# Retimed head-output split in the attention phase, and new times and DMA queues for the residual and seven-part operand loads in the last FFN product

A Trainium2 kernel in Tile, reviewed for correctness before it was run.

## The reference

~~~python
import math
import jax, jax.numpy as jnp
from jax import lax
import numpy as np
D_MODEL = 2048
BATCH = 1
SEQ = 512
DEPTH = 1
N_MIXERS = 2
N_HEADS = 16
HEAD_DIM = 128
N_KV_GROUPS = 4
HEADS_PER_GROUP = N_HEADS // N_KV_GROUPS
CMP_BLOCK = 32
CMP_STRIDE = 16
CMP_HIDDEN = 2 * HEAD_DIM
SEL_BLOCK = 64
SEL_TOPK = 16
WINDOW = 512
Q_BLOCK = 128
N_GATES = 3
KV_WIDTH = N_KV_GROUPS * HEAD_DIM
NSA_IN_COLS = N_HEADS * HEAD_DIM + 6 * KV_WIDTH + N_GATES * N_HEADS
REL_BUCKETS = 32
REL_MAX_DIST = 128
SSM_GROUP = 16
SSM_GROUPS = D_MODEL // SSM_GROUP
SSM_STATE = 64
D_FF = ((8 * D_MODEL + 2) // 3 + 255) // 256 * 256
N_NSA_LAYERS = (DEPTH + N_MIXERS - 1) // N_MIXERS
N_S5_LAYERS = DEPTH // N_MIXERS
RMS_EPS = 1e-6
NEG_INF = -1e30
FORCE_SCORE = 1e9
kernel_name = "nsa_s5_interleaved_hybrid"
def rmsnorm(x, g):
    x32 = x.astype(jnp.float32)
    y = x32 * lax.rsqrt(jnp.mean(x32 * x32, axis=-1, keepdims=True) + RMS_EPS)
    return (y * g.astype(jnp.float32)).astype(x.dtype)
def rel_bucket(dist):
    n = jnp.maximum(dist, 0)
    max_exact = REL_BUCKETS // 2
    large = max_exact + (jnp.log(jnp.maximum(n, 1).astype(jnp.float32) / max_exact)
                         / math.log(REL_MAX_DIST / max_exact)
                         * (REL_BUCKETS - max_exact)).astype(jnp.int32)
    large = jnp.minimum(large, REL_BUCKETS - 1)
    return jnp.where(n < max_exact, n, large)
def masked_softmax(s, mask):
    s = jnp.where(mask, s.astype(jnp.float32), NEG_INF)
    p = jax.nn.softmax(s, axis=-1)
    return jnp.where(mask, p, 0.0)
def nsa_mixer(h, rel_bias, w_in, w_out, pos_k, w1_k, w2_k, pos_v, w1_v, w2_v):
    Bsz, S, _ = h.shape
    G, HPG, DH = N_KV_GROUPS, HEADS_PER_GROUP, HEAD_DIM
    proj = h @ w_in
    qe = N_HEADS * DH
    bounds = [qe + i * KV_WIDTH for i in range(7)]
    q, kc, vc, ks, vs, kw, vw, gl = jnp.split(proj, bounds, axis=-1)
    q = q.reshape(Bsz, S, G, HPG, DH) * (DH ** -0.5)
    kc, vc, ks, vs, kw, vw = [a.reshape(Bsz, S, G, DH) for a in (kc, vc, ks, vs, kw, vw)]
    gates = jax.nn.sigmoid(gl.astype(jnp.float32)).astype(h.dtype).reshape(Bsz, S, N_GATES, G, HPG)
    t = jnp.arange(S, dtype=jnp.int32)
    n_cmp = (S - CMP_BLOCK) // CMP_STRIDE + 1
    starts = jnp.arange(n_cmp, dtype=jnp.int32) * CMP_STRIDE
    gidx = starts[:, None] + jnp.arange(CMP_BLOCK, dtype=jnp.int32)[None, :]
    def compress(kv, pos, w1, w2):
        blk = kv[:, gidx] + pos[None, None, :, None, :]
        blk = jnp.moveaxis(blk, 3, 2).reshape(Bsz, n_cmp, G, CMP_BLOCK * DH)
        return jax.nn.gelu(blk @ w1) @ w2
    kcc = compress(kc, pos_k, w1_k, w2_k)
    vcc = compress(vc, pos_v, w1_v, w2_v)
    dist_c = t[:, None] - (starts + CMP_BLOCK - 1)[None, :]
    mask_c = dist_c >= 0
    bias_c = rel_bias[rel_bucket(dist_c)].transpose(2, 0, 1).reshape(G, HPG, S, n_cmp)
    s_c = jnp.einsum('btghd,bcgd->bghtc', q, kcc).astype(jnp.float32) + bias_c
    p_c = masked_softmax(s_c, mask_c)
    o_c = jnp.einsum('bghtc,bcgd->btghd', p_c.astype(vcc.dtype), vcc)
    imp = p_c.sum(axis=2)
    n_sel = S // SEL_BLOCK
    ratio = SEL_BLOCK // CMP_STRIDE
    lo = CMP_BLOCK // CMP_STRIDE - 1
    count = ratio + lo
    right = max(0, (count - 1) + ratio * n_sel - lo - n_cmp)
    imp_pad = jnp.pad(imp, ((0, 0), (0, 0), (0, 0), (lo, right)))
    imp_slc = sum(imp_pad[..., k:k + ratio * n_sel:ratio] for k in range(count))
    j = jnp.arange(n_sel, dtype=jnp.int32)
    t_blk = t // SEL_BLOCK
    forced = (j[None, :] == 0) | (j[None, :] == t_blk[:, None]) | (j[None, :] == t_blk[:, None] - 1)
    causal_blk = (j * SEL_BLOCK)[None, :] <= t[:, None]
    score = jnp.where(forced, FORCE_SCORE, imp_slc)
    score = jnp.where(causal_blk, score, NEG_INF)
    k_top = min(SEL_TOPK, n_sel)
    _, sel_idx = lax.top_k(score, k_top)
    ks_blocks = ks.reshape(Bsz, n_sel, SEL_BLOCK, G, DH).transpose(0, 3, 1, 2, 4)
    vs_blocks = vs.reshape(Bsz, n_sel, SEL_BLOCK, G, DH).transpose(0, 3, 1, 2, 4)
    nq = S // Q_BLOCK
    q_chunks = q.reshape(Bsz, nq, Q_BLOCK, G, HPG, DH).transpose(1, 0, 2, 3, 4, 5)
    idx_chunks = sel_idx.reshape(Bsz, G, nq, Q_BLOCK, k_top).transpose(2, 0, 1, 3, 4)
    t0s = jnp.arange(nq, dtype=jnp.int32) * Q_BLOCK
    table_g = rel_bias.T.reshape(G, HPG, REL_BUCKETS)
    bi = jnp.arange(Bsz)[:, None, None, None]
    gi = jnp.arange(G)[None, :, None, None]
    gi5 = jnp.arange(G)[None, :, None, None, None]
    hi5 = jnp.arange(HPG)[None, None, :, None, None]
    in_blk = jnp.arange(SEL_BLOCK, dtype=jnp.int32)
    def sel_chunk(args):
        qc, ic, t0 = args
        kg = ks_blocks[bi, gi, ic].reshape(Bsz, G, Q_BLOCK, k_top * SEL_BLOCK, DH)
        vg = vs_blocks[bi, gi, ic].reshape(Bsz, G, Q_BLOCK, k_top * SEL_BLOCK, DH)
        kpos = (ic[..., None] * SEL_BLOCK + in_blk).reshape(Bsz, G, Q_BLOCK, k_top * SEL_BLOCK)
        tq = t0 + jnp.arange(Q_BLOCK, dtype=jnp.int32)
        dist = tq[None, None, :, None] - kpos
        bias = table_g[gi5, hi5, rel_bucket(dist)[:, :, None]]
        s = jnp.einsum('bqghd,bgqkd->bghqk', qc, kg).astype(jnp.float32) + bias
        p = masked_softmax(s, (dist >= 0)[:, :, None])
        return jnp.einsum('bghqk,bgqkd->bqghd', p.astype(vg.dtype), vg)
    o_s = lax.map(sel_chunk, (q_chunks, idx_chunks, t0s))
    o_s = o_s.transpose(1, 0, 2, 3, 4, 5).reshape(Bsz, S, G, HPG, DH)
    nb = S // Q_BLOCK
    n_band = WINDOW // Q_BLOCK
    def band(kv):
        padded = jnp.pad(kv, ((0, 0), (WINDOW, 0), (0, 0), (0, 0))).reshape(Bsz, nb + n_band, Q_BLOCK, G, DH)
        return jnp.concatenate([padded[:, i:i + nb] for i in range(n_band + 1)], axis=2)
    kwb, vwb = band(kw), band(vw)
    qi = jnp.arange(Q_BLOCK, dtype=jnp.int32)
    ki = jnp.arange((n_band + 1) * Q_BLOCK, dtype=jnp.int32)
    dist_w = qi[:, None] + WINDOW - ki[None, :]
    key_abs = jnp.arange(nb, dtype=jnp.int32)[:, None] * Q_BLOCK - WINDOW + ki[None, :]
    mask_w = ((dist_w >= 0) & (dist_w < WINDOW))[None] & (key_abs >= 0)[:, None, :]
    bias_w = rel_bias[rel_bucket(dist_w)].transpose(2, 0, 1).reshape(G, HPG, Q_BLOCK, -1)
    qw = q.reshape(Bsz, nb, Q_BLOCK, G, HPG, DH)
    s_w = jnp.einsum('bjqghd,bjkgd->bjghqk', qw, kwb).astype(jnp.float32) + bias_w
    p_w = masked_softmax(s_w, mask_w[:, None, None])
    o_w = jnp.einsum('bjghqk,bjkgd->bjqghd', p_w.astype(vwb.dtype), vwb).reshape(Bsz, S, G, HPG, DH)
    o = (gates[:, :, 0, :, :, None] * o_c + gates[:, :, 1, :, :, None] * o_s
         + gates[:, :, 2, :, :, None] * o_w)
    return o.reshape(Bsz, S, N_HEADS * DH) @ w_out
def s5_mixer(h, A_re, A_im, log_dt, B_re, B_im, C_re, C_im, D_skip, w_glu):
    Bsz, S, D = h.shape
    f32 = jnp.float32
    A_re, A_im, log_dt = A_re.astype(f32), A_im.astype(f32), log_dt.astype(f32)
    B_re, B_im, C_re, C_im = B_re.astype(f32), B_im.astype(f32), C_re.astype(f32), C_im.astype(f32)
    u = h.astype(f32).reshape(Bsz, S, SSM_GROUPS, SSM_GROUP)
    dt = jnp.exp(log_dt)[:, None]
    decay = jnp.exp(A_re * dt)
    ab_re = decay * jnp.cos(A_im * dt)
    ab_im = decay * jnp.sin(A_im * dt)
    pr, pi_ = ab_re - 1.0, ab_im
    den = A_re * A_re + A_im * A_im
    cf_re = (pr * A_re + pi_ * A_im) / den
    cf_im = (pi_ * A_re - pr * A_im) / den
    bb_re = cf_re[..., None] * B_re - cf_im[..., None] * B_im
    bb_im = cf_re[..., None] * B_im + cf_im[..., None] * B_re
    bu_re = jnp.einsum('bsgc,gnc->bsgn', u, bb_re)
    bu_im = jnp.einsum('bsgc,gnc->bsgn', u, bb_im)
    a_re = jnp.broadcast_to(ab_re, bu_re.shape)
    a_im = jnp.broadcast_to(ab_im, bu_im.shape)
    def combine(e1, e2):
        a1r, a1i, b1r, b1i = e1
        a2r, a2i, b2r, b2i = e2
        return (a1r * a2r - a1i * a2i, a1r * a2i + a1i * a2r,
                a2r * b1r - a2i * b1i + b2r, a2r * b1i + a2i * b1r + b2i)
    _, _, x_re, x_im = lax.associative_scan(combine, (a_re, a_im, bu_re, bu_im), axis=1)
    y = (jnp.einsum('bsgn,gcn->bsgc', x_re, C_re) - jnp.einsum('bsgn,gcn->bsgc', x_im, C_im)
         + D_skip.astype(f32).reshape(SSM_GROUPS, SSM_GROUP) * u)
    y = jax.nn.gelu(y).reshape(Bsz, S, D).astype(h.dtype)
    z = y @ w_glu
    return z[..., :D] * jax.nn.sigmoid(z[..., D:])
def swiglu(h, w_in, w_out):
    z = h @ w_in
    a, b = z[..., :D_FF], z[..., D_FF:]
    return (jax.nn.silu(a) * b) @ w_out
def setup_inputs(seed: int = 0) -> dict:
    key = jax.random.key(seed)
    ks = jax.random.split(key, 32)
    def nrm(k, shape, scale):
        return jax.random.normal(k, shape, jnp.float32) * scale
    D, H, DH, G, N, C = D_MODEL, N_HEADS, HEAD_DIM, SSM_GROUPS, SSM_STATE, SSM_GROUP
    n_idx = jnp.arange(N, dtype=jnp.float32)
    return {
        "x": nrm(ks[0], (BATCH, SEQ, D), 1.0),
        "rel_bias": nrm(ks[1], (REL_BUCKETS, H), 0.2),
        "mix_norm_g": 1.0 + nrm(ks[2], (DEPTH, D), 0.02),
        "ffn_norm_g": 1.0 + nrm(ks[3], (DEPTH, D), 0.02),
        "final_norm_g": 1.0 + nrm(ks[4], (D,), 0.02),
        "nsa_w_in": nrm(ks[5], (N_NSA_LAYERS, D, NSA_IN_COLS), D ** -0.5),
        "nsa_w_out": nrm(ks[6], (N_NSA_LAYERS, H * DH, D), (H * DH) ** -0.5),
        "cmp_pos_k": nrm(ks[7], (N_NSA_LAYERS, CMP_BLOCK, DH), 0.1),
        "cmp_w1_k": nrm(ks[8], (N_NSA_LAYERS, CMP_BLOCK * DH, CMP_HIDDEN), (CMP_BLOCK * DH) ** -0.5),
        "cmp_w2_k": nrm(ks[9], (N_NSA_LAYERS, CMP_HIDDEN, DH), CMP_HIDDEN ** -0.5),
        "cmp_pos_v": nrm(ks[10], (N_NSA_LAYERS, CMP_BLOCK, DH), 0.1),
        "cmp_w1_v": nrm(ks[11], (N_NSA_LAYERS, CMP_BLOCK * DH, CMP_HIDDEN), (CMP_BLOCK * DH) ** -0.5),
        "cmp_w2_v": nrm(ks[12], (N_NSA_LAYERS, CMP_HIDDEN, DH), CMP_HIDDEN ** -0.5),
        "s5_A_re": -0.5 + nrm(ks[13], (N_S5_LAYERS, G, N), 0.01),
        "s5_A_im": math.pi * n_idx + nrm(ks[14], (N_S5_LAYERS, G, N), 0.01),
        "s5_log_dt": jax.random.uniform(ks[15], (N_S5_LAYERS, G), jnp.float32,
                                        math.log(1e-3), math.log(1e-1)),
        "s5_B_re": nrm(ks[16], (N_S5_LAYERS, G, N, C), (2 * C) ** -0.5),
        "s5_B_im": nrm(ks[17], (N_S5_LAYERS, G, N, C), (2 * C) ** -0.5),
        "s5_C_re": nrm(ks[18], (N_S5_LAYERS, G, C, N), (2 * N) ** -0.5),
        "s5_C_im": nrm(ks[19], (N_S5_LAYERS, G, C, N), (2 * N) ** -0.5),
        "s5_D": nrm(ks[20], (N_S5_LAYERS, D), 1.0),
        "s5_w_glu": nrm(ks[21], (N_S5_LAYERS, D, 2 * D), D ** -0.5),
        "ffn_w_in": nrm(ks[22], (DEPTH, D, 2 * D_FF), D ** -0.5),
        "ffn_w_out": nrm(ks[23], (DEPTH, D_FF, D), D_FF ** -0.5),
    }
def reference(x, rel_bias, mix_norm_g, ffn_norm_g, final_norm_g, nsa_w_in, nsa_w_out,
              cmp_pos_k, cmp_w1_k, cmp_w2_k, cmp_pos_v, cmp_w1_v, cmp_w2_v,
              s5_A_re, s5_A_im, s5_log_dt, s5_B_re, s5_B_im, s5_C_re, s5_C_im, s5_D, s5_w_glu,
              ffn_w_in, ffn_w_out):
    h = x
    for i in range(DEPTH):
        hn = rmsnorm(h, mix_norm_g[i])
        li = i // N_MIXERS
        if i % N_MIXERS == 0:
            h = h + nsa_mixer(hn, rel_bias, nsa_w_in[li], nsa_w_out[li],
                              cmp_pos_k[li], cmp_w1_k[li], cmp_w2_k[li],
                              cmp_pos_v[li], cmp_w1_v[li], cmp_w2_v[li])
        else:
            h = h + s5_mixer(hn, s5_A_re[li], s5_A_im[li], s5_log_dt[li], s5_B_re[li], s5_B_im[li],
                             s5_C_re[li], s5_C_im[li], s5_D[li], s5_w_glu[li])
        h = h + swiglu(rmsnorm(h, ffn_norm_g[i]), ffn_w_in[i], ffn_w_out[i])
    return rmsnorm(h, final_norm_g)
_drawn_inputs = setup_inputs
def setup_inputs(seed=0):
    import zlib
    import numpy as np
    out = dict(_drawn_inputs(seed))
    spreads = {}
    factors = {'mix_norm_g': 8.0,
     'ffn_norm_g': 4.072,
     'final_norm_g': 8.207,
     'cmp_pos_k': 8.0,
     'cmp_pos_v': 8.0}
    for name, (base, spread) in spreads.items():
        noise = np.random.default_rng([zlib.crc32(name.encode()), seed]).standard_normal(out[name].shape)
        drawn = base * np.exp(spread * noise) if base else spread * noise
        out[name] = __import__('jax').numpy.asarray(drawn.astype(out[name].dtype))
    for name, factor in factors.items():
        out[name] = (out[name] * factor).astype(out[name].dtype)
    return out
~~~

## The kernel before

This version passed the check below.

Parts that the change does not touch are left out, as marked.

~~~python
import math
from contextlib import ExitStack
import numpy as np
import concourse.bass as bass
import concourse.tile as tile
from concourse import mybir
from concourse._compat import with_exitstack
from concourse.masks import make_identity
F32 = mybir.dt.float32
F32R = mybir.dt.float32r
I32 = mybir.dt.int32
AF = mybir.ActivationFunctionType
OP = mybir.AluOpType
AX = mybir.AxisListType
PSUM = bass.MemoryType.PSUM
DRAM = bass.MemoryType.DRAM
S, D, H, DH, G, HPG = 512, 2048, 16, 128, 4, 4
NT, KC = S // 128, D // 128
WIN, DFF = 5168, 5632
NCMP, NB, MAXD = 31, 32, 128
EPS, NEG, SCALE = 1e-6, -1e30, DH ** -0.5
UL, CL = 640, 62
C_KC, C_VC, C_KS, C_VS, C_KW, C_VW, C_GL = (2048 + 512 * i for i in range(7))
RAW, CONV = 3, 4
N_SPILL = 6
BARE = 1
NF = DFF // 128
N_PLAIN = 3
N_TAIL = 4
KEPT = (3, 8, 13, 16, 18)
SEVEN = [KEPT + x for x in ((6, 11), (6, 11, 0, 1, 2, 4)) + 2 * ((6, 11, 0, 1, 2, 4, 5, 7),)]
ORDER = [tuple(range(22)),
# ... lines 33 to 35 left out
TP_GAP, HN_GAP = 40, 48
RESYNC = 14
SPREAD = UL
# ... lines 39 to 51 left out
class Weights:
    def __init__(self, nc, raw, conv, specs):
# ... lines 54 to 56 left out
        self.at, self.off = 0, {}
        self.queue, self.late = nc.sync, None
    def load(self):
        i = self.nd
        self.nd += 1
        nk, ncol, parts = self.specs[i]
        t = self.raw.tile([128, 1024], F32, name="raw")
# ... lines 64 to 67 left out
    def split(self):
# ... lines 69 to 73 left out
        else:
            c0 = self.off.get(i, self.at)
            hi = self.conv.tile([128, 1088], F32R, name="whi")[:, c0:]
            lo = self.conv.tile([128, 1088], F32R, name="wlo")[:, c0:]
# ... lines 78 to 90 left out
    def lows(self, after, upto=-1):
        while self.late and (self.late[0][1] > after or self.late[0][0] <= upto):
            self.late.pop(0)[2]()
    def ahead(self, n):
# ... lines 95 to 149 left out
def nsa_block(ctx: ExitStack, tc: tile.TileContext, x, rel_bias, mix_g, ffn_g, fin_g, w_in, w_out,
              pos_k, w1k, w2k, pos_v, w1v, w2v, f_in, f_out, onehot, out):
    nc = tc.nc
    mm, act, dve, pool = nc.tensor.matmul, nc.scalar.activation, nc.vector, nc.gpsimd
    ctx.enter_context(tc.manual_schedule())
    const = ctx.enter_context(tc.tile_pool(name="const", bufs=1))
    smallp = ctx.enter_context(tc.tile_pool(name="smallp", bufs=3))
    rawp = ctx.enter_context(tc.tile_pool(name="rawp", bufs=RAW))
    convp = ctx.enter_context(tc.tile_pool(name="convp", bufs=CONV))
    dram = ctx.enter_context(tc.tile_pool(name="dram", bufs=1, space=DRAM))
    front, early = ctx.enter_context(ExitStack()), ctx.enter_context(ExitStack())
    hnp = front.enter_context(tc.tile_pool(name="hnp", bufs=1))
    psx = ctx.enter_context(tc.tile_pool(name="psx", bufs=2, space=PSUM))
    specs, specs2, marks, off = granules(w_in, w1k, w1v, w_out, f_in, f_out)
    W = Weights(nc, rawp, convp, specs)
    W.at, W.off = 48, off
    ident = const.tile([128, 128], F32, name="ident")
    make_identity(nc, ident)
    pool.memset(hnp.tile([128, HN_GAP], F32, name="hn_gap"), 0.0)
    hn_h, hn_l = hn_t = [hnp.tile([128, KC, S], F32R, name=f"hn_{x}") for x in "hl"]
    d_t = dram.tile([H, UL], F32, name="d_t")
    d_u = dram.tile([128, H * UL], F32, name="d_u")
    d_c = dram.tile([H, 16 * CL], F32, name="d_c")
    d_o = dram.tile([12, 128, S], F32, name="d_o")
    d_h = dram.tile([S, 256 * N_SPILL], F32, name="d_h")
    d_p = [dram.tile([128, 8, 32 * (NT - k)], F32, name=f"d_p{k}") for k in range(NT)]
    d_pc = dram.tile([128, 128], F32, name="d_pc")
    d_r = dram.tile([NT, 128, D], F32, name="d_r")
    d_a = dram.tile([NF // 2, 128, 2 * S], F32, name="d_a")
    d_s = dram.tile([NF // 2, 2, 128, 1792], F32, name="d_s")
    def tok(t):
        return slice(128 * t, 128 * (t + 1))
    warm = const.tile([128, 1], F32, name="warm")
    epsc = const.tile([128, 1], F32, name="epsc")
    dve.memset(epsc, EPS)
    def rstd_steps(ss, y):
        a = smallp.tile([128, 1], F32, name="ms")
        b = smallp.tile([128, 1], F32, name="nt")
# ... lines 188 to 199 left out
    def rstd(ss):
        y = smallp.tile([128, 1], F32, name="rs")
        run(rstd_steps(ss, y))
        return y
    def scaled(src, y, gb, dst):
        for j in range(4):
            c = slice(512 * j, 512 * (j + 1))
            dve.scalar_tensor_tensor(dst[:, c], src[:, c], y, gb[:, c], op0=OP.mult, op1=OP.mult)
    def transposed(xn, js, tiles):
        ps = []
        for j, p in zip(js, tiles):
            p = p.rearrange("p (k c) -> p k c", k=4)
            for i in range(4):
                k = 4 * j + i
                nc.tensor.transpose(p[:, i], xn[:, 128 * k:128 * (k + 1)], ident)
            ps.append((slice(4 * j, 4 * j + 4), p))
        return ps
    def his(ps, t, to=None):
        for k, p in ps:
            act((to or (hn_h, hn_l))[0][:, k, tok(t)], p, AF.Copy)
    def los(ps, t, between=iter(()), to=None):
        h, l = to or (hn_h, hn_l)
        for k, p in ps:
            dve.tensor_tensor(l[:, k, tok(t)], p, h[:, k, tok(t)].bitcast(F32), op=OP.subtract)
            next(between, None)
            next(between, None)
    def turned(xn, js, t):
        ps = transposed(xn, js, [ps3.tile([128, 512], F32, name="pp") for _ in js])
# ... lines 228 to 233 left out
    def ws(ps, gi, g, c0=0, c1=S, start=None, end=None, of=None):
        for u in range(2):
            cs = slice(128 * u, 128 * (u + 1))
            if end and gi == 3 and u:
                W.ahead(3)
            for k in range(4):
                kk = 4 * gi + k
                st = (kk == 0) if start is None else (start and kk == 0)
                three(ps[u][:, c0:c1], g[0][:, k, cs], g[1][:, k, cs],
                      *(x[:, kk, c0:c1] for x in of or (hn_h, hn_l)), st, kk == KC - 1)
                if end and gi == 3 and k == 3:
                    end(u)
# ... lines 246 to 257 left out
    keep = mixer.enter_context(tc.tile_pool(name="keep", bufs=1))
    qp = mixer.enter_context(tc.tile_pool(name="qp", bufs=3))
    gates = keep.tile([128, NT, H, 3], F32, name="gates")
    biasc = keep.tile([128, H, 55], F32, name="biasc")
    ybc = keep.tile([128, S], F32, name="ybc")
    ssq = keep.tile([128, NT, 2], F32, name="ssq")
    ymul, yneg, ytmp = (keep.tile([128, NT], F32, name=n) for n in ("ymul", "yneg", "ytmp"))
    kcc_h = keep.tile([128, G, 32], F32R, name="kcc_h")
    kcc_l = keep.tile([128, G, 32], F32R, name="kcc_l")
    vcc = keep.tile([96, G, 128], F32R, name="vcc")
    KK, VV, Q = {}, {}, {}
    def kv_tiles(p, i):
        KK[i] = tuple(p.tile([128, 32 + 2 * S], F32R, name=f"k{i}{n}") for n in "hl")
        VV[i] = tuple(p.tile([128, NT, 256], F32R, name=f"v{i}{n}") for n in "hl")
    kv_tiles(keep, 0)
    def normed(p, scale=1.0):
        t = keep.tile([128, S], F32, name="yt", bufs=2)
# ... lines 275 to 289 left out
    def q_out(ps, h0):
        def end(u):
            Q[h0 + u] = tuple(qp.tile([128, S], F32R, name=f"q{n}") for n in "hl")
            split_from(normed(ps[u], SCALE), Q[h0 + u][0], Q[h0 + u][1])
        return end
    with ExitStack() as st1:
        ps1 = st1.enter_context(tc.tile_pool(name="ps1", bufs=2, space=PSUM))
        turns = iter(range(1000))
        def proj_tiles(n=2):
            return [(ps1 if next(turns) % 4 > 1 else psx).tile([128, 512], F32, name="proj") for _ in range(n)]
        c0p = st1.enter_context(tc.tile_pool(name="c0p", bufs=1))
        posT = c0p.tile([128, 2, 32], F32, name="posT")
        pos = c0p.tile([32, 2, 128], F32, name="pos")
        tab = c0p.tile([H, UL + 16 * CL], F32, name="tab")
        with ExitStack() as st0:
            xp = st0.enter_context(tc.tile_pool(name="xp", bufs=1))
            xt = [xp.tile([128, D], F32, name=f"x{t}") for t in range(NT)]
            junk = xp.tile([128, 1024], F32, name="junk")
            g16 = xp.tile([KC, 128], F32, name="g16")
            gcol = xp.tile([128, KC], F32, name="gcol")
            relt = xp.tile([NB + 1, H], F32, name="relt")
            oh = xp.tile([NB + 1, UL], F32R, name="oh")
            ohr = xp.tile([NB + 1, UL], F32, name="ohr")
            rel_hl = [xp.tile([NB + 1, H], F32R, name=f"rel_{n}") for n in "hl"]
            ones = xp.tile([128, 128], F32R, name="ones")
            diag_hl = [xp.tile([128, NT, 128], F32R, name=f"diag_{n}") for n in "hl"]
            diag = xp.tile([128, NT, 128], F32, name="diag")
            pool.dma_start(g16, mix_g.rearrange("o (k p) -> (o k) p", p=128))
            pool.dma_start(relt[:NB, :], rel_bias)
            pool.dma_start(ohr, onehot)
            for q in range(4):
                for t in range(NT):
                    eng = nc.scalar if q < 2 and t % 2 else nc.sync
                    eng.dma_start(xt[t][:, 512 * q:512 * (q + 1)], x[tok(t), 512 * q:512 * (q + 1)])
                if q < 2:
                    W.load()
                if q == 0:
                    W.queue = nc.scalar
                    W.load()
                    W.queue = nc.sync
                    act(warm, epsc, AF.Sqrt)
            pool.dma_start(pos[:, 0], pos_k)
            pool.dma_start(pos[:, 1], pos_v)
            dve.memset(hn_h[:, KC - 1].bitcast(F32), 1.0)
            dve.memset(relt[NB:NB + 1, :], NEG)
# ... lines 335 to 337 left out
            def bank(shape):
                return ps1.tile(shape, F32, name=next(names))
# ... lines 340 to 373 left out
            def spare(shape):
                return ps1.tile(shape, F32, name="proj")
# ... lines 376 to 380 left out
            split_from(relt, *rel_hl)
            pool.tensor_copy(oh, ohr)
            ps = [bank([128, S]) for _ in range(4)]
            for t in range(NT):
# ... lines 385 to 441 left out
            W.ahead(2)
            pool.dma_start(d_t, tab[:, :UL])
            pool.dma_start(d_c, tab[:, UL:])
            for a in range(8):
                pool.dma_start(biasc[16 * a:16 * a + 16],
                               bass.AP(tensor=d_c.tensor, offset=d_c.offset + 7 - a,
                                       ap=[[CL, 16], [16 * CL, H], [1, 55]]))
            def spread_steps():
                for c0 in range(0, H * UL, SPREAD):
                    nc.sync.dma_start(d_u[:, c0:c0 + SPREAD], bass.AP(tensor=d_t.tensor, offset=d_t.offset + c0,
                                                                      ap=[[0, 128], [1, SPREAD]]))
                    yield
            spread = spread_steps()
        cp = st1.enter_context(tc.tile_pool(name="cp", bufs=1))
        cp.tile([128, 32], F32, name="blk_gap")
        blk_h = cp.tile([128, 32, G, 32], F32R, name="blk_h")
        blk_l = cp.tile([128, 32, G, 32], F32R, name="blk_l")
        kvT = cp.tile([128, G, S], F32, name="kvT")
        w2 = cp.tile([128, 2, 2, 128], F32, name="w2")
        hidT = cp.tile([128, 2, 128], F32, name="hidT")
        for i, w in enumerate((w2k, w2v)):
            pool.dma_start(w2[:, i], w.rearrange("(k p) c -> p k c", p=128))
        dve.memset(blk_h[:, :, :, NCMP:].bitcast(F32), 0.0)
        dve.memset(blk_l[:, :, :, NCMP:].bitcast(F32), 0.0)
        def kv_out(ps, g0):
            return lambda u: dve.tensor_tensor(kvT[:, g0 + u], ps[u], ybc, op=OP.mult)
        def build_blk(i, g):
            f = cp.tile([128, 32, NCMP], F32, name="blkf", bufs=2)
# ... lines 470 to 481 left out
        def gelu(ps):
            h = cp.tile([128, 256], F32, name="hid")
            t = cp.tile([128, 256], F32, name="hidt")
# ... lines 485 to 492 left out
        def hid_T(h):
            p = ps1.tile([128, 2, 128], F32, name="tr")
# ... lines 495 to 510 left out
        ps, hk = proj_tiles(), ps1.tile([128, 256], F32, name="mlp")
# ... lines 512 to 525 left out
        ps, hv = proj_tiles(4), ps1.tile([128, 256], F32, name="mlp")
        ge = cp.tile([128, NT, 3, H], F32, name="ge")
        for i in range(8):
# ... lines 529 to 538 left out
            if i == 1:
                p = ps1.tile([128, 128], F32, name="tr")
# ... lines 541 to 550 left out
        rowm = cp.tile([128, 1], F32, name="rowm")
        pool.memset(rowm, 1.0)
        pool.affine_select(out=rowm, in_=rowm, pattern=[[0, 1]], base=-(32 - 1), channel_multiplier=1,
                           compare_op=OP.is_ge, fill=0.0)
        dve.tensor_scalar(gates[:, 0, :, 0], gates[:, 0, :, 0], rowm, None, op0=OP.mult)
# ... lines 556 to 567 left out
        p = ps1.tile([96, G, 128], F32, name="tr")
# ... lines 569 to 574 left out
    with ExitStack() as st2:
        ap_ = st2.enter_context(tc.tile_pool(name="ap", bufs=1))
        ps2 = st2.enter_context(tc.tile_pool(name="ps2", bufs=1, space=PSUM))
        psy = st2.enter_context(tc.tile_pool(name="psy", bufs=2, space=PSUM))
        sc = ps2.tile([128, 3, 512], F32, name="s").rearrange("p a c -> p (a c)")
        TB, HS = {}, {}
        def load_bias(h):
            if h < H:
                TB[h] = ap_.tile([128, S], F32, name="tb", bufs=2)
                pool.dma_start(TB[h], bass.AP(tensor=d_u.tensor, offset=d_u.offset + h * UL + 127,
                                              ap=[[H * UL - 1, 128], [1, S]]))
        load_bias(0)
        load_bias(1)
        PB = [ap_.tile([128, 32 + 2 * S], F32, name=f"p{i}") for i in range(2)]
        for p in PB:
            pool.memset(p[:, NCMP:32], 0.0)
        T = [ap_.tile([128, 8 + (k == 0), 32 * (NT - k)], F32, name=f"turned{k}") for k in range(NT)]
        PT = [ap_.tile([128, 4, 2, 32 * (NT - k)], F32, name=f"pt{k}") for k in range(NT)]
        PC = ap_.tile([96, S], F32, name="pc")
        kv_tiles(ap_, 1)
        pairs = iter(range(1000))
        def proj2():
            p = (psx, psy)[next(pairs) % 2]
            return [p.tile([128, 512], F32, name="proj") for _ in range(2)]
# ... lines 599 to 620 left out
                        if i == 3 and t % 2 and k == 3:
                            b = t // 2
                            for c in (2 * b, 2 * b + 1):
                                v_out(ps[b][:, c % 2], c, VV[g % 2][0][:, c], VV[g % 2][1][:, c])
                        if k % 2:
                            yield
        N_BACK = 11
        BACK = [10.5, 12, 13.5, 17.2, 19, 21, 25.5, 27, 38, 41, 44]
        SPLIT = [18.6, 21.2, 24.5, 27.5, 31, 37, 40.5, 44, 50, 54, 58]
        def reload_o(e):
            nc.sync.dma_start(hn_l[:, e].bitcast(F32), d_o[e])
        def back_hi(e):
            act(hn_h[:, e], hn_l[:, e].bitcast(F32), AF.Copy)
        def back_lo(e):
            dve.tensor_tensor(hn_l[:, e], hn_l[:, e].bitcast(F32), hn_h[:, e].bitcast(F32), op=OP.subtract)
        def partial(*cbs):
            pss = [[p.rearrange("p (t c) -> p t c", t=2) for p in proj2()] for _ in cbs]
            st = []
            for i in range(3):
                for cb, ps in zip(cbs, pss):
                    c = slice(256 * cb, 256 * (cb + 1))
                    w = W.take()
                    for t in range(NT):
                        if i == 2 and t == 2:
                            W.ahead(3)
                        for k in range(4):
# ... lines 647 to 649 left out
                            if h == 11 and t % 2:
                                b = t // 2
                                if cb == BARE:
                                    o = keep.tile([128, S], F32, name="yt", bufs=2).rearrange(
                                        "p (t c) -> p t c", t=2)
                                    dve.tensor_copy(o, ps[b])
                                else:
                                    o = st[b]
                                    dve.tensor_tensor(o, o, ps[b], op=OP.add)
                                pool.dma_start(d_h[256 * b:256 * (b + 1), c].rearrange("(t p) c -> p t c", p=128), o)
                            if k % 2:
                                yield
                        if i == 1 and t < 2 and cb != BARE:
                            st.append(ap_.tile([128, 512], F32, name="stage", bufs=2).rearrange(
                                "p (t c) -> p t c", t=2))
                            nc.sync.dma_start(st[t], x[256 * t:256 * (t + 1), c].rearrange("(t p) c -> p t c", p=128))
        def dense():
            yield from qpair(2)
# ... lines 668 to 676 left out
        def scores(h, t):
            g, n = h // HPG, 128 * (t + 1)
            (qh, ql), (kh, kl) = Q[h], KK[g % 2]
            if t == NT - 1:
                ms = ap_.tile([128, 2, NT, 3], F32, name="ms")
# ... lines 682 to 705 left out
        def turn(t):
            for k in range(t, -1, -1):
                src = PB[t % 2][:, 32 + 256 * k if k else 0:32 + 256 * (k + 1)]
                dve.transpose(T[k][:, :, 32 * (t - k):32 * (t - k + 1)], src.rearrange("p (j a) -> p j a", a=32))
            nc.sync.dma_start(d_p[t], T[t][:, t == 0:])
            if t == 0:
                nc.sync.dma_start(d_pc, T[0][:, 0])
        def fetch(k):
            for j in range(4):
                nc.sync.dma_start(PT[k][32 * j:32 * j + 32].rearrange("p i b r -> p i (b r)"),
                                  d_p[k][:, 2 * j:2 * j + 2].rearrange("(i a) b r -> a i (b r)", i=4))
        def fetch_c():
            for n in range(3):
                nc.sync.dma_start(PC[32 * n:32 * n + 32].rearrange("a (i r) -> a i r", i=4),
                                  d_pc.rearrange("(i a) r -> a i r", i=4))
        SEQ = [(None, 3), (None, 2), (0, 1), (1, 1), (0, 0), (1, 0), (-1, 0)]
        R = sc[:, 1280:].rearrange("p (a i r) -> p a i r", a=2, i=4)
        def part_hi(h, i):
            b, kt = SEQ[i]
            n = S - 128 * kt
            t = ap_.tile([128, 1024], F32R, name="pt_hl", bufs=3)
# ... lines 727 to 747 left out
        def values(h, i):
# ... lines 749 to 751 left out
            if i == 1:
                s["o"] = ps2.tile([128, 512], F32, name="o")
# ... lines 754 to 773 left out
        def out_hi(h):
            s = HS[h]
            if h < N_BACK:
                s["st"] = ap_.tile([128, S], F32, name="stage", bufs=2)
# ... lines 778 to 781 left out
            if h < N_BACK:
                nc.sync.dma_start(d_o[h], s["st"])
        def out_lo(h):
            s = HS.pop(h)
            if h >= N_BACK:
                dve.tensor_tensor(s["f"][1], s["o"], s["f"][0].bitcast(F32), op=OP.subtract)
        START = {3: 1.5, 2: 8, 1: 15, 0: 21}
        VALUE = [27.5 - 32, 13.5] + [4.5 + 3.05 * i for i in range(4, 9)]
        HI = [23.2 - 32, 7.9] + [p - 5.4 for p in VALUE[2:]]
        LO = [25.2 - 32, 10.3] + [p - 3.2 for p in VALUE[2:]]
        def steps(h):
# ... lines 793 to 801 left out
                ev.append((VALUE[0] + 33.1, fold, g))
            if h >= 0:
                ev += [(.2, load_bias, h + 2), (2.5, fetch, 0), (2.6, fetch_c)]
                for i in range(1, len(SEQ)):
                    ev += [(HI[i], part_hi, h, i), (LO[i], part_lo, h, i), (VALUE[i], values, h, i)]
                ev.append((VALUE[-1] + .5, whole, h))
                ev += [(VALUE[-1] + 1, out_hi, h), (VALUE[-1] + 2, out_lo, h)]
            for e, (p, q) in enumerate(zip(BACK, SPLIT)):
                for n, f in ((p, reload_o), (q, back_hi), (q + 3.5, back_lo)):
                    if h == (11 if n < 32 else 12):
                        ev.append((n if n < 32 else (n - 32) * 32 / (6 * N_SPILL), f, e))
            return sorted(ev, key=lambda e: e[0])
        W.queue, W.late = pool, []
        for h in range(-1, H):
            share = 32 if h < 12 else 6 * N_SPILL
            ev = steps(h)
            for n in range(share):
# ... lines 819 to 827 left out
        W.lows(0)
        W.queue, W.late = nc.sync, None
    mixer.close()
    n2_hl = hn_t
    resid = ctx.enter_context(ExitStack())
    accp = resid.enter_context(tc.tile_pool(name="accp", bufs=1))
    ps3 = early.enter_context(tc.tile_pool(name="ps3", bufs=4, space=PSUM))
    acc = accp.tile([128, NT, D], F32, name="acc")
    spill = 256 * N_SPILL
    nc.sync.dma_start(acc[:, :, spill:], x[:, spill:].rearrange("(t p) c -> p t c", p=128))
    def load_sum(t, eng=nc.sync):
        eng.dma_start(acc[:, t, :spill], d_h[tok(t)])
    load_sum(0, pool)
    def add(t, cb, p):
        a = acc[:, t, 512 * cb:512 * (cb + 1)]
        dve.tensor_tensor(a, a, p, op=OP.add)
    def tokmajor(po, w, lhs, first, last, t):
# ... lines 845 to 847 left out
    def out_tiles():
        return [psx.tile([128, 512], F32, name="proj") for _ in range(2)] + [
            ps3.tile([128, 512], F32, name="po", bufs=2) for _ in range(2)]
    def heads(i):
        return lambda k: (hn_h[:, 2 * i + k], hn_l[:, 2 * i + k])
    with tc.tile_pool(name="n2", bufs=1) as n2:
        act(warm, epsc, AF.Sqrt)
        gb2 = n2.tile([128, D], F32, name="gb2")
        pool.dma_start(gb2, ffn_g[0:1, :].to_broadcast([128, D]))
        xn = n2.tile([128, D + 64], F32, name="xn")
        xbare = n2.tile([128, NT, 256], F32, name="xbare")
        nc.sync.dma_start(xbare, x[:, 256 * BARE:256 * (BARE + 1)].rearrange("(t p) c -> p t c", p=128))
        wr_h = n2.tile([128, 7, 1024], F32R, name="wr_h")
        wr_l = n2.tile([128, 7, 1024], F32R, name="wr_l")
# ... lines 862 to 873 left out
        for t in range(NT):
            a = acc[:, t, 256 * BARE:256 * (BARE + 1)]
            dve.tensor_tensor(a, a, xbare[:, t], op=OP.add)
            ss = smallp.tile([128, 4], F32, name="ss4")
            po = out_tiles()
            for cb in range(4):
# ... lines 880 to 886 left out
                if cb == 3:
                    pool.dma_start(d_r[t], acc[:, t])
                if t and cb in (1, 2):
                    turned(xn, (2 * cb - 2, 2 * cb - 1), t - 1)
                act(po[cb], acc[:, t, 512 * cb:512 * (cb + 1)], AF.Square, accum_out=ss[:, cb:cb + 1])
            scaled(acc[:, t], rstd(ss), gb2, xn)
            W.ahead((0, 1, 3, 3)[t])
        pa = [ps3.tile([128, 512], F32, name="pp") for _ in range(2)]
# ... lines 895 to 903 left out
    sp = front.enter_context(tc.tile_pool(name="sp", bufs=1))
    s_h = [sp.tile([128, KC // 2, 256], F32R, name=f"s{i}h") for i in range(3)]
    s_l = [sp.tile([128, KC // 2, 256], F32R, name=f"s{i}l") for i in range(3)]
    tp = ctx.enter_context(tc.tile_pool(name="tp", bufs=2, side="right"))
    ep = front.enter_context(tc.tile_pool(name="ep", bufs=2, side="right"))
    T1, T2 = slice(0, 256), slice(256, 512)
    def f32(t):
        return t.bitcast(F32)
# ... lines 912 to 916 left out
    def sums(tmp):
        def flat(t):
            return t[:, :1024].rearrange("p (k c) -> p k c", k=4)
        a21, s4 = (flat(tp.tile([128, 1600], F32, name="thi")) for _ in range(2))
        s1, a11 = (flat(tp.tile([128, 1600], F32, name="tlo")) for _ in range(2))
        for u in range(2):
            a12 = s4 if u else tmp.tile([128, 4, 256], F32, name="s4")
            k = [slice(8 * u, 8 * u + 4), slice(8 * u + 4, 8 * u + 8)]
            o = slice(4 * u, 4 * u + 4)
            def quarter(t, half, c):
                plus(t, f32(hn_h[:, k[half], c]), f32(hn_l[:, k[half], c]))
# ... lines 928 to 951 left out
    E = {}
    def gate_out(p):
        return E[p][:, :4].rearrange("p a c -> p (a c)")
    def plain_out(p, ps):
        E[p] = ep.tile([128, 6, 256], F32, name="E")
# ... lines 957 to 964 left out
    def keep_a(p):
        pool.dma_start(d_a[p // 2], gate_out(p))
        del E[p], E[p - 1]
    n_raw = [0]
    raws, prod = {}, {}
    def load_unit(q):
        p, u = N_PLAIN + q // 2, q % 2
        v = []
        for i in range(2):
            n_raw[0] += 1
            t = (tp.tile([128, 1024], F32, name="rawx", bufs=1) if n_raw[0] % 4 == 0 else
                 rawp.tile([128, 1024], F32, name="raw"))
            v.append(t.rearrange("p (k c) -> p k c", k=4))
            nc.sync.dma_start(v[i], mat(f_in, 128 * (8 * u + 4 * i), 4, ffn_col(p), 256, 2 * DFF))
        raws[q] = v
    def split_unit(q):
        ra, rb = raws.pop(q)
        b11, b12, b21, b22 = ra[:, :, :128], ra[:, :, 128:], rb[:, :, :128], rb[:, :, 128:]
        ttf = tp.tile([128, 1536], F32, name="tt", bufs=1)
# ... lines 984 to 989 left out
        for r in (ra, rb):
            r = r.rearrange("p k c -> p (k c)")
            h, l = (convp.tile([128, 1088], F32R, name=f"w{n}")[:, :1024] for n in ("hi", "lo"))
# ... lines 993 to 996 left out
        h, l = (tp.tile([128, 1600], F32R, name=f"t{n}")[:, c0:c0 + 1536] for n in ("hi", "lo"))
# ... lines 998 to 1005 left out
    HOME = dict(p1=(0, 0), p4=(0, 1), p2=(1, 0), p6=(1, 1), p5=(2, 0), p3=(2, 1), p7=(3, 0))
# ... lines 1007 to 1027 left out
    def merge(p):
        A, B, C, F = banks.pop(p)
        p += N_PLAIN
        e = E[p] = ep.tile([128, 6, 256], F32, name="E")
# ... lines 1032 to 1044 left out
    NQ = 2 * (2 * NF // 2 - N_PLAIN)
    with tc.tile_pool(name="tmp", bufs=1) as tmp:
# ... lines 1047 to 1054 left out
        for p in range(N_PLAIN):
            if p:
                pa = [ps3.tile([128, 512], F32, name="pp") for _ in range(2)]
# ... lines 1058 to 1069 left out
        for u in range(2):
            k = slice(8 * u, 8 * u + 4)
            act(hn_h[:, k, T2], S4[u], AF.Copy)
            sub(hn_l[:, k, T2], S4[u], f32(hn_h[:, k, T2]))
    early.close()
    pf = ctx.enter_context(tc.tile_pool(name="pf", bufs=2, space=PSUM))
    def ffn_banks():
        return [psx.tile([128, 512], F32, name="proj")] + [pf.tile([128, 512], F32, name=f"f{i}")
                                                           for i in range(1, 4)]
    W2 = Weights(nc, rawp, convp, specs2)
    pool.memset(tp.tile([128, TP_GAP], F32, name="gap", bufs=1), 0.0)
    seq = [(b, j) for b in range(4) for j in ORDER[b]]
    NU = len(seq)
    a_raw, a_hl, seven, passing = {}, {}, {}, []
    held, free = {}, {"rawx": -1, "tt": -1}
    for n, (b, j) in enumerate(seq[:-N_TAIL]):
        home = "tt"
        if j not in SEVEN[b]:
# ... lines 1088 to 1090 left out
    def load_a(m):
        for n, (home, after) in held.items():
            if after == m:
                t = tp.tile([128, 1024 if home == "rawx" else 1536], F32, name=home, bufs=1)
                a_raw[n] = t[:, :2 * S]
                nc.sync.dma_start(a_raw[n], d_a[seq[n][1]])
    def split_a(n):
        if n in held:
            h, l = (tp.tile([128, 1600], F32R, name=f"t{x}")[:, :2 * S] for x in ("hi", "lo"))
# ... lines 1100 to 1102 left out
        elif n < NU - N_TAIL:
            a_hl[n] = seven[seq[n][1]] if seq[n][1] in KEPT else passing.pop(0)
        if n > 1:
            load_a(n)
    def load_tail(i):
        n = NU - N_TAIL + i
        a_hl[n] = [asl.tile([128, 1792], F32R, name=f"a{x}")[:, 48:48 + 2 * S] for x in "hl"]
        nc.sync.dma_start(f32(a_hl[n][1]), d_a[seq[n][1]])
    def split_tail(i):
        h, l = a_hl[NU - N_TAIL + i]
# ... lines 1113 to 1115 left out
    def weight_sums(n):
        def first(r):
            b11, b12, b21, b22 = (r[:, 256 * i:256 * (i + 1)] for i in range(4))
            ttf = tp.tile([128, 1536], F32, name="tt", bufs=1)[:, :768]
            c0 = 0 if n and seq[n - 1][1] in SEVEN[seq[n - 1][0]] else 32
            tt = ttf.rearrange("p (n c) -> p n c", n=3)
            sub(tt[:, 0], b22, b12)
# ... lines 1123 to 1125 left out
            def rest():
                t = [tp.tile([128, 1600], F32R, name=f"t{x}") for x in ("hi", "lo")]
# ... lines 1128 to 1130 left out
                for d0, d1, s0, s1 in cuts:
                    sub(t[1][:, d0:d1], ttf[:, s0:s1], f32(t[0][:, d0:d1]))
                t_hl[n] = [[x[:, c0 or 256:][:, :256], x[:, 512:768], x[:, 768:1024]] for x in t]
            return rest
        return first
    for n, (b, j) in enumerate(seq):
        if j in SEVEN[b]:
            W2.sums[n] = weight_sums(n)
# ... lines 1139 to 1154 left out
    late = ctx.enter_context(tc.tile_pool(name="late", bufs=1))
    acc = late.tile([128, NT, D], F32, name="acc")
    late.tile([128, 16], F32, name="late_gap")
    asl = ctx.enter_context(tc.tile_pool(name="asl", bufs=len(KEPT)))
    ast = ctx.enter_context(tc.tile_pool(name="ast", bufs=2))
    late2 = ctx.enter_context(tc.tile_pool(name="late2", bufs=1))
    ss = [late2.tile([128, 4 + t // 3], F32, name=f"sf{t}") for t in range(NT)]
    n_visit = [0]
    scratch = [acc[:, :, 1024:1536], acc[:, :, 1536:]]
    forms = [n for n, (b, j) in enumerate(seq) if j in SEVEN[b] and (not b or j not in SEVEN[b - 1])]
    visits = [n for n, (b, j) in enumerate(seq) if j in SEVEN[b] and j not in KEPT]
    n_early = sum(n < 2 * len(ORDER[0]) for n in forms)
    form_raw = [scratch[i % 2 if i < n_early else 1] for i in range(len(forms))]
    def load_residual(c):
        pool.dma_start(acc[:, :, c], d_r[:, :, c].rearrange("t p c -> p t c"))
    def load_form(i):
        nc.sync.dma_start(form_raw[i][:, :2], d_a[seq[forms[i]][1]].rearrange("p (n c) -> p n c", n=2))
    def form(i):
        j = seq[forms[i]][1]
        a, m = form_raw[i][:, :2], form_raw[i][:, 2:]
        a11, a21, a12, a22 = a[:, 0, :256], a[:, 0, 256:], a[:, 1, :256], a[:, 1, 256:]
        s1, s3, s2, s4 = m[:, 0, :256], m[:, 0, 256:], m[:, 1, :256], m[:, 1, 256:]
        h, l = ((asl if j in KEPT else ast).tile([128, 1792], F32R, name=f"a{x}") for x in "hl")
        if forms[i] in visits:
            n_visit[0] += 1
        keep_seven(j, h, l)
        parts = [(h[:, :256], l[:, :256], a11), (h[:, 256:768], l[:, 256:768], a[:, 1]),
# ... lines 1182 to 1192 left out
        yield
        sub(parts[2][1], m, f32(parts[2][0]))
        if j not in KEPT:
            for k, x in enumerate((h, l)):
                pool.dma_start(d_s[j, k], x.bitcast(F32))
        later = [k for k in range(i + 1, len(forms)) if form_raw[k] is form_raw[i]]
        if later:
            load_form(later[0])
        if i + 1 == n_early:
            load_residual(slice(1024, 1536))
        yield
    def keep_seven(j, h, l):
        x = [x.rearrange("p (n c) -> p n c", n=7) for x in (h, l)]
        if j in KEPT:
            seven[j] = x
        else:
            passing.append(x)
    def load_seven(n):
        while n_visit[0] < len(visits):
            v = visits[n_visit[0]]
            if v in forms or sum(x > n for x in visits[:n_visit[0]]) >= 2:
                break
            h, l = (ast.tile([128, 1792], F32R, name=f"a{x}") for x in "hl")
            for i, x in enumerate((h, l)):
                pool.dma_start(x.bitcast(F32), d_s[seq[v][1], i])
            keep_seven(seq[v][1], h, l)
            n_visit[0] += 1
    load_form(0)
    for n in range(2):
        load_a(n)
    load_form(1)
    forming = {n: form(i) for i, n in enumerate(forms)}
    def plain_tile(n, w, t, first, last):
        for k in range(2):
            ah, al = (x[:, S * k:S * (k + 1)][:, tok(t)] for x in a_hl[n])
            three(po[t], ah, al, w[0][:, k], w[1][:, k], first and k == 0, last and k == 1)
    L = dict(p1=0, p2=1, p4=2, p5=3, p7=4, p6=5, p3=6)
    def seven_unit(n, w, first):
# ... lines 1231 to 1234 left out
        for name in ("p7", "p6", "p1", "p5", "p2", "p3", "p4"):
            for u in range(2):
                if name in qs:
                    o, new = qs[name][:, 256 * u:256 * (u + 1)], seq[n][1] == first and u == 0
                else:
                    o = po[2 * (name == "p4") + u][:, 256 * (name == "p3"):][:, :256]
# ... lines 1241 to 1243 left out
    def merge_sums(b, qs):
        c = slice(512 * b, 512 * b + 256), slice(512 * b + 256, 512 * b + 512)
        m = late2.tile([128, 1024], F32, name="m")
        u2, u3 = m[:, :512], m[:, 512:]
# ... lines 1248 to 1250 left out
        plus(u2, u3, qs["p6"])
        plus(acc[:, :2, c[0]], acc[:, :2, c[0]], halves(u3))
        plus(u3, u2, qs["p7"])
        plus(acc[:, 2:, c[0]], acc[:, 2:, c[0]], halves(u3))
        mm2 = m.rearrange("p (a c) -> p a c", a=2)
        plus(mm2, mm2, qs["p5"].unsqueeze(1).to_broadcast([128, 2, 512]))
        plus(acc[:, :, c[1]], acc[:, :, c[1]], m.rearrange("p (t c) -> p t c", t=4))
    def ready(b, gf):
        c = slice(512 * b, 512 * (b + 1))
        for t in range(NT):
            junk = late2.tile([128, 1024], F32, name="m")[:, :512]
            act(junk, acc[:, t, c], AF.Square, accum_out=ss[t][:, b:b + 1])
            dve.tensor_tensor(acc[:, t, c], acc[:, t, c], gf, op=OP.mult)
            yield
    w8, todo = [], iter(())
    n, na, pending = 0, 2, None
    for b in range(4):
# ... lines 1268 to 1273 left out
        for i, j in enumerate(units):
# ... lines 1275 to 1294 left out
                for t in range(NT):
                    plain_tile(n, w, t, not started, b < 3 and i == len(units) - 1)
            started = True
            if j == last7:
                pending = b, qs
            load_seven(n)
            if i >= 4:
                next(todo, None)
            if (b, i) in ((0, 13), (1, 0)):
                load_residual(slice(512 * b, 512 * (b + 1)))
            if (b, i) == (2, 18):
                load_residual(slice(1536, 2048))
            if i == 12:
                gf = late2.tile([128, 512], F32, name="gf")
                nc.sync.dma_start(gf, fin_g[None, 512 * b:512 * (b + 1)].to_broadcast([128, 512]))
            n += 1
        if b < 3:
            for t in range(NT):
# ... lines 1313 to 1316 left out
    def last_columns(t, o, c0, c1, j):
        a = acc[:, t, 1536 + c0:1536 + c1]
        dve.tensor_tensor(a, a, o, op=OP.add)
        act(o, a, AF.Square, accum_out=ss[t][:, j:j + 1])
    def known(t, j):
        p = smallp.tile([128, 1], F32, name="ms")
# ... lines 1323 to 1325 left out
    def factor(t, j, p):
        a, y = (smallp.tile([128, 1], F32, name=x) for x in ("nt", "rs"))
        s = late2.tile([128, 1], F32, name="root")
# ... lines 1329 to 1335 left out
    def send(t, y, on_act):
        for cb in (3, 1, 0, 2):
            src = acc[:, t, 512 * cb:512 * (cb + 1)]
            if cb == 3:
                dve.scalar_tensor_tensor(src, src, y, gf, op0=OP.mult, op1=OP.mult)
            elif cb in on_act:
                act(src, src, AF.Copy, scale=y)
            else:
                dve.tensor_scalar(src, src, y, None, op0=OP.mult)
            eng = nc.scalar if cb == 2 and cb in on_act else nc.sync
            eng.dma_start(out[tok(t), 512 * cb:512 * (cb + 1)], src)
    for t in range(NT - 1):
        for i in range(N_TAIL):
# ... lines 1349 to 1351 left out
        if not t:
            merge_sums(*pending)
            a = acc[:, NT - 1, 1792:]
            dve.tensor_tensor(a, a, po[NT - 1][:, 256:], op=OP.add)
        p = known(t, 3)
# ... lines 1357 to 1366 left out
    def weighted(c0, c1):
        dve.tensor_tensor(gf[:, c0:c1], acc[:, t, 1536 + c0:1536 + c1], gf[:, c0:c1], op=OP.mult)
    last_columns(t, ends[0], 0, 256, 3)
    p = known(t, 4)
# ... lines 1371 to 1373 left out
    y = factor(t, 4, p)
    for cb, eng in ((0, nc.sync), (1, nc.scalar), (3, nc.sync), (2, nc.sync)):
        c = slice(512 * cb, 512 * (cb + 1))
        src = gf if cb == 3 else acc[:, t, c]
        if cb == 1:
            act(src, src, AF.Copy, scale=y)
        else:
            dve.tensor_scalar(src, src, y, None, op0=OP.mult)
        eng.dma_start(out[tok(t), c], src)
_INS = ["x", "rel_bias", "mix_norm_g", "ffn_norm_g", "final_norm_g", "nsa_w_in", "nsa_w_out",
        "cmp_pos_k", "cmp_w1_k", "cmp_w2_k", "cmp_pos_v", "cmp_w1_v", "cmp_w2_v", "ffn_w_in", "ffn_w_out"]
_FLAT = {"x", "nsa_w_in", "nsa_w_out", "cmp_pos_k", "cmp_w1_k", "cmp_w2_k", "cmp_pos_v", "cmp_w1_v",
         "cmp_w2_v", "ffn_w_in", "ffn_w_out"}
def kernel(**inputs):
# ... lines 1388 to 1391 left out
    def give(name, a):
        arrays[name] = a
        args.append(nc.dram_tensor(name, a.shape, mybir.dt.from_np(a.dtype), kind="ExternalInput").ap())
# ... lines 1395 to 1398 left out
    args.append(nc.dram_tensor("out_0", (1, S, D), F32, kind="ExternalOutput").ap()[0])
# ... lines 1400 to 1404 left out
~~~

## The change

The change smooths queue and engine load. One head's hi/lo split moves earlier, so that both halves finish before the partial output projection starts. In the second FFN product, several loads leave the GpSimd queue for the sync queue during the first column block. Residual columns are fetched at fixed units of that block, and prefetch of stored seven-part operands is limited to eight units ahead.

~~~diff
--- before.py
+++ after.py
@@ -625,9 +625,9 @@
                         if k % 2:
                             yield
         N_BACK = 11
         BACK = [10.5, 12, 13.5, 17.2, 19, 21, 25.5, 27, 38, 41, 44]
-        SPLIT = [18.6, 21.2, 24.5, 27.5, 31, 37, 40.5, 44, 50, 54, 58]
+        SPLIT = [18.6, 21.2, 24.5, 27.5, 28.2, 37, 40.5, 44, 50, 54, 58]
         def reload_o(e):
             nc.sync.dma_start(hn_l[:, e].bitcast(F32), d_o[e])
         def back_hi(e):
             act(hn_h[:, e], hn_l[:, e].bitcast(F32), AF.Copy)
@@ -806,9 +806,9 @@
                     ev += [(HI[i], part_hi, h, i), (LO[i], part_lo, h, i), (VALUE[i], values, h, i)]
                 ev.append((VALUE[-1] + .5, whole, h))
                 ev += [(VALUE[-1] + 1, out_hi, h), (VALUE[-1] + 2, out_lo, h)]
             for e, (p, q) in enumerate(zip(BACK, SPLIT)):
-                for n, f in ((p, reload_o), (q, back_hi), (q + 3.5, back_lo)):
+                for n, f in ((p, reload_o), (q, back_hi), (q + (.35 if e == 4 else 3.5), back_lo)):
                     if h == (11 if n < 32 else 12):
                         ev.append((n if n < 32 else (n - 32) * 32 / (6 * N_SPILL), f, e))
             return sorted(ev, key=lambda e: e[0])
         W.queue, W.late = pool, []
@@ -1164,10 +1164,10 @@
     forms = [n for n, (b, j) in enumerate(seq) if j in SEVEN[b] and (not b or j not in SEVEN[b - 1])]
     visits = [n for n, (b, j) in enumerate(seq) if j in SEVEN[b] and j not in KEPT]
     n_early = sum(n < 2 * len(ORDER[0]) for n in forms)
     form_raw = [scratch[i % 2 if i < n_early else 1] for i in range(len(forms))]
-    def load_residual(c):
-        pool.dma_start(acc[:, :, c], d_r[:, :, c].rearrange("t p c -> p t c"))
+    def load_residual(c, eng=pool):
+        eng.dma_start(acc[:, :, c], d_r[:, :, c].rearrange("t p c -> p t c"))
     def load_form(i):
         nc.sync.dma_start(form_raw[i][:, :2], d_a[seq[forms[i]][1]].rearrange("p (n c) -> p n c", n=2))
     def form(i):
         j = seq[forms[i]][1]
@@ -1197,10 +1197,8 @@
                 pool.dma_start(d_s[j, k], x.bitcast(F32))
         later = [k for k in range(i + 1, len(forms)) if form_raw[k] is form_raw[i]]
         if later:
             load_form(later[0])
-        if i + 1 == n_early:
-            load_residual(slice(1024, 1536))
         yield
     def keep_seven(j, h, l):
         x = [x.rearrange("p (n c) -> p n c", n=7) for x in (h, l)]
         if j in KEPT:
@@ -1209,13 +1207,13 @@
             passing.append(x)
     def load_seven(n):
         while n_visit[0] < len(visits):
             v = visits[n_visit[0]]
-            if v in forms or sum(x > n for x in visits[:n_visit[0]]) >= 2:
+            if v in forms or v > n + 8 or sum(x > n for x in visits[:n_visit[0]]) >= 2:
                 break
             h, l = (ast.tile([128, 1792], F32R, name=f"a{x}") for x in "hl")
             for i, x in enumerate((h, l)):
-                pool.dma_start(x.bitcast(F32), d_s[seq[v][1], i])
+                (nc.sync if n < 22 else pool).dma_start(x.bitcast(F32), d_s[seq[v][1], i])
             keep_seven(seq[v][1], h, l)
             n_visit[0] += 1
     load_form(0)
     for n in range(2):
@@ -1299,10 +1297,12 @@
                 pending = b, qs
             load_seven(n)
             if i >= 4:
                 next(todo, None)
-            if (b, i) in ((0, 13), (1, 0)):
-                load_residual(slice(512 * b, 512 * (b + 1)))
+            if (b, i) in ((0, 14), (1, 0)):
+                load_residual(slice(512 * b, 512 * (b + 1)), pool if b else nc.sync)
+            if (b, i) == (0, 19):
+                load_residual(slice(1024, 1536), nc.sync)
             if (b, i) == (2, 18):
                 load_residual(slice(1536, 2048))
             if i == 12:
                 gf = late2.tile([128, 512], F32, name="gf")
~~~

## The check

The check is the build for the chip, then a run in the instruction-level simulator with its race detector on. The run must end, and the outputs must be finite and agree with the reference within bounds. The ways it can end:

A. it passes
B. a data race: two accesses to the same memory (SBUF, PSUM or DRAM) that nothing orders, a PSUM bank conflict among them
C. a semaphore race: a wait that different increments can meet, or an increment or clear that is not ordered with a wait and can change what the wait sees
D. deadlock or hang: instructions wait on each other for ever, whether the build finds the cycle, the simulator stops, or the run times out
E. NaN or inf turns up in an output or on the way
F. wrong values: finite, but they differ from the reference by more than the check allows
G. a read of memory that was never written or still holds another tile's data, or an access out of bounds
H. the build refuses the kernel: no space, an operand or instruction that the hardware rules do not allow, or a check of the builder such as low-precision accumulation
I. the chip stops the program with an error

## The review, before the run

**Least trusted place: the residual load for columns 1024:1536.**
These columns are not idle memory. `scratch = [acc[:, :, 1024:1536], acc[:, :, 1536:]]` makes them staging for `form`. `load_form` puts `d_a` into `[:, :2]`, and `m = form_raw[i][:, 2:]` holds the sums.

The users can be counted:
- `SEVEN[0]` is KEPT plus (6, 11). Sorted by unit, this gives forms 0 to 6 at units 3, 6, 8, 11, 13, 16, 18.
- `SEVEN[1]` adds 0, 1, 2, 4, which gives forms 7 to 10, all with n in 22..43.
- `SEVEN[2]` adds 5 and 7, which gives forms 11 and 12.
- `n_early` counts n < 2 * 22 = 44, so it is 11.
- `form_raw[i] = scratch[i % 2]` for i < 11, so forms 0, 2, 4, 6, 8 and 10 use columns 1024:1536.

The old code loaded the residual under `if i + 1 == n_early`, after form 10, the last user of that scratch. The new code loads it at `(b, i) == (0, 19)`.

Form 10 cannot have run by then. Forms 7 to 10 are outside KEPT and take tiles from `ast`, which has `bufs=2`. Those tiles are held until their units in block 1, n >= 22. At n = 19 at most two of the four forms can exist.

The trace from there:
1. Form 6 must finish before unit 18. It calls `load_form(8)` into columns 1024:1536.
2. At n = 19 the residual DMA overwrites all of `acc[:, :, 1024:1536]`. If form 8 has not yet read its input, it takes residual values as FFN activations.
3. When form 8 ends, its `later` list issues `load_form(10)` into the same columns, over token tiles 0 and 1 of the residual.
4. Form 10 then writes `m` over token tiles 2 and 3.

No visible line reloads these columns. The other calls cover 0:512, 512:1024 and 1536:2048. Block 2 then accumulates FFN output onto activations and their sums instead of the residual. The row sum of squares from `ready` is wrong too, so the final norm spreads the error over all 2048 columns. The written operands are ordinary floats, so the result stays finite.

**Ordering.** All these accesses go through the tracked `acc` tile. The write-after-write between the DMAs and the reads by `form` get waits in program order. The program order itself is wrong, so the race detector has nothing to report. The bytes were written and belong to `acc`, so no unwritten or stale-tile read is reported either.

**Head split.** The 13 projection blocks of 32 steps fill h = -1..11. The last is consistent with the query pair for heads 14 and 15. In it `hn[:, 4]` is last read near step 8 + 4 = 12. The reload is at 19, `back_hi` at 28.2 and `back_lo` at 28.55, sorted in that order and all in h = 11. Head 4 is first read by `partial` after step 32. Safe.

**`load_residual` for columns 0:512 at (0, 14).** These columns are never scratch, and block 0 is merged after unit 18. Safe.

**`v > n + 8`.** `load_seven` runs after each unit, so a visit is fetched about eight units ahead once a slot is free. The limit of two outstanding is unchanged, and `passing` keeps visit order if forms start fewer than eight units ahead. Likely safe.

**Sync queue for `d_s` reads.** The `d_s` writes by `form` precede them in program order, and the DRAM tile is tracked. Slot releases they wait for come from earlier units. No cycle found.

**Shapes and space.** `load_residual(c, eng=pool)` keeps its access patterns. Nothing is cast, so SP may issue it: the Trainium skill's "DMA: Bandwidth & Descriptors" ties only cast and accumulate to GpSimd. No pool grew, and PSUM use is untouched.

**Size of the error.** A quarter of the columns lose their residual and gain unrelated activations of comparable size. That is far beyond rounding.

Chances: A 4%, B 2%, C 1%, D 3%, E 1%, F 87%, G 1%, H 1%, I 0%.

Forecast: F.

## The result

The version gave wrong values.

~~~text
output 0 (1, 512, 2048): relative error 5.978e-01 (under 2e-2 is asked for); farthest at (0, 470, 1533): -86.91484069824219 for 5.620361804962158
~~~

## The repair

A later version passed the same check. Against the failing version:

~~~diff
--- before.py
+++ after.py
@@ -1192,18 +1192,20 @@
         act(parts[2][0], m, AF.Copy)
         yield
         sub(parts[2][1], m, f32(parts[2][0]))
         if j not in KEPT:
             for k, x in enumerate((h, l)):
                 pool.dma_start(d_s[j, k], x.bitcast(F32))
         later = [k for k in range(i + 1, len(forms)) if form_raw[k] is form_raw[i]]
         if later:
             load_form(later[0])
+        if i + 1 == n_early:
+            load_residual(slice(1024, 1536))
         yield
     def keep_seven(j, h, l):
         x = [x.rearrange("p (n c) -> p n c", n=7) for x in (h, l)]
         if j in KEPT:
             seven[j] = x
         else:
             passing.append(x)
     def load_seven(n):
         while n_visit[0] < len(visits):
@@ -1292,22 +1294,20 @@
             else:
                 for t in range(NT):
                     plain_tile(n, w, t, not started, b < 3 and i == len(units) - 1)
             started = True
             if j == last7:
                 pending = b, qs
             load_seven(n)
             if i >= 4:
                 next(todo, None)
-            if (b, i) in ((0, 14), (1, 0)):
-                load_residual(slice(512 * b, 512 * (b + 1)), pool if b else nc.sync)
-            if (b, i) == (0, 19):
-                load_residual(slice(1024, 1536), nc.sync)
+            if (b, i) in ((0, 14), (0, 19)):
+                load_residual(slice(0, 512) if i == 14 else slice(512, 1024), nc.sync)
             if (b, i) == (2, 18):
                 load_residual(slice(1536, 2048))
             if i == 12:
                 gf = late2.tile([128, 512], F32, name="gf")
                 nc.sync.dma_start(gf, fin_g[None, 512 * b:512 * (b + 1)].to_broadcast([128, 512]))
             n += 1
         if b < 3:
             for t in range(NT):
                 add(t, b, po[t])
~~~

## Which parts matter

Each of these was run through the same check:

- only the part of the repair at lines 1201 to 1201 (from `yield`) of the failing version: gave wrong values ("output 0 (1, 512, 2048): relative error 1.840e-01 (under 2e-2 is asked for); farthest at (0, 217, 1190): -1.344137191772461 for -10.394366264343262")
- only the part of the repair at lines 1301 to 1304 (from `if (b, i) in ((0, 14), (1, 0)):`) of the failing version: gave wrong values, as before

## Why

**The fault.** The new lines `if (b, i) == (0, 19):` and `load_residual(slice(1024, 1536), nc.sync)` fetch a residual into columns that are still staging space. `scratch = [acc[:, :, 1024:1536], acc[:, :, 1536:]]` lends columns 1024:1536 to `form`. `load_form` puts activations from `d_a` into token tiles 0 and 1, and the sums `m = form_raw[i][:, 2:]` go into tiles 2 and 3.

**Who uses the staging, and when.** `ORDER[0]` is `range(22)` and `SEVEN[0]` is KEPT plus 6 and 11, so forms 0 to 6 belong to units 3, 6, 8, 11, 13, 16 and 18. `SEVEN[1]` adds four operands, giving forms 7 to 10 at n in 22..43. So `n_early` is 11, and `scratch[i % 2 ...]` gives columns 1024:1536 to forms 0, 2, 4, 6, 8 and 10.

Forms 7 to 10 take tiles from `ast`, which has `bufs=2`, and those tiles serve units in block 1. So form 10 cannot have run by n = 19. The passing version loaded the residual under `if i + 1 == n_early:`, after form 10. The change deleted that line and loads too early instead.

**Two harms follow.**
1. The early load overwrites staged data that a form has yet to read. Form 6's end loads form 8's input, and form 8's end loads form 10's. The operands formed from the damaged data are wrong.
2. Form 10 later writes over the residual, and nothing shown loads it again. Block 2 then accumulates onto leftover staging data.

The farthest element fits the second harm. Token 470 is in tile 3, and column 1533 is offset 509 of the staging. That place is `m[:, 1, 256:]`, which `form` calls `s4`. The values are ordinary floats, and the `acc` accesses follow program order, so the result is finite and only the comparison objects. The final norm scales each row by a factor from a sum of squares that includes the bad columns, which spreads the error.

**What the repair does.** Both hunks are needed, as the runs of parts show.
- Restoring only the load after form 10 still fails, at 1.840e-01. The final residual is then in place, but the load at (0, 19) still damages a form's staged data.
- Changing only the calls in the unit loop still gives wrong values. The early load is gone, but no load of columns 1024:1536 remains.

Together they put the load back behind its last staging user. This cures the cause and does not merely silence the check.

Within the second hunk, the operative part is that (0, 19) no longer loads 1024:1536. It now loads 512:1024, which is never staging. Moving that load from (1, 0) to (0, 19) is placement: the first passing version had it at (1, 0). Keeping it at (1, 0) alongside the rest of the repair is not run.

The repair keeps the earlier head split, the `v > n + 8` limit, the sync queue for `d_s` reads and the load of columns 0:512 at (0, 14). None of them is the cause.

**Not settled.** The lines that step the forms are left out, so whether form 8's or form 10's staged data was hit is open. The size 5.978e-01 is not derived here. No figure is printed for the second partial run.

## On a chip

Yes. The load stands in the wrong place in the program, so a chip that keeps every semaphore wait would overwrite the same staged data and lose the same residual, and would return wrong finite numbers without an error. This rests on the code; no chip run is shown.

## The review in hindsight

The review was right in cause and letter. The deciding step was to list the users of `scratch` by number, find that `n_early` is 11, and conclude "Form 10 cannot have run by then" from `bufs=2` on `ast` and units n >= 22. It also saw that no visible line reloads these columns, and that the tracked order would keep the race detector silent. The farthest element lies where its fourth step placed `m`, in token tiles 2 and 3.

One real gap is in the size estimate: "A quarter of the columns lose their residual and gain unrelated activations". That counts only the lost residual. The review's own second step had the early load corrupting a form's input, but left it conditional and out of the estimate. The run with the late load restored shows this harm alone gives 1.840e-01, about nine times the bound. It also shows that putting the deleted line back is not enough while the early call stays.

## What to carry to other kernels

When a load is moved, list every other use of its destination, including views that lend the same columns as scratch, and number the last use as scratch. A load placed before that point can do two separate harms: it destroys staged data not yet read, and it is itself overwritten later. Adding a second load at the right place cures only the latter, as the partial run showed. Tracked dependencies order accesses as written, so a load written at the wrong place can give wrong values with no race report.
